# A change to a kernel

A Trainium2 kernel in Tile. Each change is traced through the code before it is run; then its result is given, and at the end why.

## The inputs

From the reference program:

~~~python
D_MODEL = 1024
BATCH = 1
SEQ = 256
DEPTH = 2
HEAD_DIM = 64
NSA_HEADS = 6
NSA_KV_GROUPS = 2
NSA_REP = NSA_HEADS // NSA_KV_GROUPS
N_BRANCH = 3
CMP_LEN = 32
CMP_STRIDE = 16
CMP_HIDDEN = 2 * HEAD_DIM
SEL_BLOCK = 64
SEL_TOP_N = 16
WINDOW = 512
NSA_Q_BLOCK = 32
MLA_HEADS = 5
MLA_Q_RANK = 256
MLA_KV_RANK = 128
MLA_NOPE_DIM = 64
MLA_ROPE_DIM = 32
MLA_V_DIM = 64
ATTN_Q_BLOCK = 128
RET_HEADS = 5
RET_CHUNK = 128
ROPE_THETA = 500000.0
PARTIAL_ROPE_DIM = HEAD_DIM // 4
RET_THETA = 10000.0
D_FF = 4 * D_MODEL
NORM_EPS = 1e-6
NEG_INF = -1e30
FORCE_SCORE = 1e9
NSA_Q_W = NSA_HEADS * HEAD_DIM
NSA_KV_W = NSA_KV_GROUPS * HEAD_DIM
NSA_GATE_W = NSA_HEADS * N_BRANCH
MLA_OUT_W = MLA_HEADS * MLA_V_DIM
RET_W = RET_HEADS * HEAD_DIM
MIX_WIDTH = NSA_Q_W + MLA_OUT_W + RET_W
IN_SIZES = (NSA_Q_W, NSA_KV_W, NSA_KV_W, NSA_KV_W, NSA_KV_W, NSA_KV_W, NSA_KV_W, NSA_GATE_W,
            MLA_Q_RANK, MLA_KV_RANK, MLA_ROPE_DIM, RET_W, RET_W, RET_W, RET_W)
def setup_inputs(seed: int = 0) -> dict:
    key = jax.random.key(seed)
    ks = jax.random.split(key, 24)
    def nrm(k, shape, scale):
        return scale * jax.random.normal(k, shape, F32)
    def gain(k, shape):
        return 1.0 + 0.02 * jax.random.normal(k, shape, F32)
    offs = jax.random.randint(ks[1], (BATCH, 1), 0, 4096)
    positions = (jnp.arange(SEQ, dtype=jnp.int32)[None, :] + offs).astype(jnp.int32)
    return {
        'x': nrm(ks[0], (BATCH, SEQ, D_MODEL), 1.0),
        'positions': positions,
        'ln1_gain': gain(ks[2], (DEPTH, D_MODEL)),
        'w_in': nrm(ks[3], (DEPTH, D_MODEL, N_IN), D_MODEL ** -0.5),
        'cmp_pos_k': nrm(ks[4], (DEPTH, CMP_LEN, HEAD_DIM), 0.1),
        'cmp_w1_k': nrm(ks[5], (DEPTH, CMP_LEN * HEAD_DIM, CMP_HIDDEN), (CMP_LEN * HEAD_DIM) ** -0.5),
        'cmp_w2_k': nrm(ks[6], (DEPTH, CMP_HIDDEN, HEAD_DIM), CMP_HIDDEN ** -0.5),
        'cmp_pos_v': nrm(ks[7], (DEPTH, CMP_LEN, HEAD_DIM), 0.1),
        'cmp_w1_v': nrm(ks[8], (DEPTH, CMP_LEN * HEAD_DIM, CMP_HIDDEN), (CMP_LEN * HEAD_DIM) ** -0.5),
        'cmp_w2_v': nrm(ks[9], (DEPTH, CMP_HIDDEN, HEAD_DIM), CMP_HIDDEN ** -0.5),
        'mla_q_norm': gain(ks[10], (DEPTH, MLA_Q_RANK)),
        'mla_w_uq': nrm(ks[11], (DEPTH, MLA_Q_RANK, MLA_HEADS * (MLA_NOPE_DIM + MLA_ROPE_DIM)), MLA_Q_RANK ** -0.5),
        'mla_kv_norm': gain(ks[12], (DEPTH, MLA_KV_RANK)),
        'mla_w_ukv': nrm(ks[13], (DEPTH, MLA_KV_RANK, MLA_HEADS * (MLA_NOPE_DIM + MLA_V_DIM)), MLA_KV_RANK ** -0.5),
        'ret_gn_gain': gain(ks[14], (DEPTH, RET_HEADS, HEAD_DIM)),
        'w_out': nrm(ks[15], (DEPTH, MIX_WIDTH, D_MODEL), MIX_WIDTH ** -0.5),
        'ln2_gain': gain(ks[16], (DEPTH, D_MODEL)),
        'w_up': nrm(ks[17], (DEPTH, D_MODEL, D_FF), D_MODEL ** -0.5),
        'w_down': nrm(ks[18], (DEPTH, D_FF, D_MODEL), D_FF ** -0.5),
        'final_gain': gain(ks[19], (D_MODEL,)),
    }
def setup_inputs(seed=0):
    import zlib
    import numpy as np
    out = dict(_drawn_inputs(seed))
    spreads = {}
    factors = {'ln1_gain': 2.82,
     'cmp_pos_k': 8.0,
     'mla_q_norm': 8.0,
     'mla_kv_norm': 8.0,
     'ret_gn_gain': 6.718,
     'final_gain': 8.054,
     'cmp_pos_v': 6.319,
     'ln2_gain': 5.424}
    for name, (base, spread) in spreads.items():
        noise = np.random.default_rng([zlib.crc32(name.encode()), seed]).standard_normal(out[name].shape)
        drawn = base * np.exp(spread * noise) if base else spread * noise
        out[name] = __import__('jax').numpy.asarray(drawn.astype(out[name].dtype))
    for name, factor in factors.items():
        out[name] = (out[name] * factor).astype(out[name].dtype)
    return out
~~~

## The kernel

This version passes the check below. Parts that the changes do not touch are left out, as marked.

~~~python
from contextlib import ExitStack
import concourse.bass as bass
import concourse.tile as tile
from concourse import mybir
from concourse._compat import with_exitstack
F32 = mybir.dt.float32
F32R = mybir.dt.float32r
I32 = mybir.dt.int32
AF = mybir.ActivationFunctionType
ALU = mybir.AluOpType
AX = mybir.AxisListType
P = 128
D = 1024
S = 256
DEPTH = 2
DFF = 4096
EPS = 1e-6
BIG = 3e38
O_Q, O_KC, O_VS, O_A, O_R = 0, 384, 768, 1152, 1586
W_A = 434
C_ID, C_INV, N_C0 = 0, 128, 176
C_TRI, C_CM, C_VALID, C_BLK, C_DEC, N_C1 = 0, 384, 416, 417, 801, 801 + 5 * 256
MAGIC = 12582912.0
PI_LO = 3.1415925
def _parts():
    import math
    from decimal import Decimal, getcontext
    getcontext().prec = 40
    two_pi = 2.0 * math.pi
    pi = Decimal("3.14159265358979323846264338327950288419716939937510")
    def cut(v, lsbs):
        out = []
        for lsb in lsbs:
            k = int(v / Decimal(lsb))
            out.append(float(Decimal(k) * Decimal(lsb)))
            v -= Decimal(k) * Decimal(lsb)
        out.append(float(v))
        return out
    big = cut(2 * pi * 2048, [4.0, 2.0 ** -10])
    small = cut(2 * pi, [2.0 ** -9, 2.0 ** -21])
    return big, small, two_pi
# ... lines 42 to 68 left out
):
    nc = tc.nc
    const = ctx.enter_context(tc.tile_pool(name="const", bufs=1))
    p1 = ctx.enter_context(tc.tile_pool(name="p1", bufs=1))
    p2 = ctx.enter_context(tc.tile_pool(name="p2", bufs=2))
    rawp = ctx.enter_context(tc.tile_pool(name="rawp", bufs=4))
    splitp = ctx.enter_context(tc.tile_pool(name="splitp", bufs=5))
    accp = ctx.enter_context(tc.tile_pool(name="accp", bufs=4, space=bass.MemoryType.PSUM))
    wkp = ctx.enter_context(tc.tile_pool(name="wkp", bufs=4, space=bass.MemoryType.PSUM))
    def acc(name):
        return accp.tile([P, 512], F32, name=name, tag="acc")
    def wk(name):
        return wkp.tile([P, 512], F32, name=name, tag="wk")
    def scr(name, shape, dtype=F32):
        return p2.tile(shape, dtype, name=name, tag="s", bufs=7)
    def prob(name, shape, dtype=F32):
        return p2.tile(shape, dtype, name=name, tag="pr", bufs=6)
    def probT(name, shape, dtype=F32):
        return p2.tile(shape, dtype, name=name, tag="pT", bufs=4)
    def split(hi, lo, src):
        nc.scalar.copy(out=hi, in_=src)
        nc.vector.tensor_sub(lo, src, hi.bitcast(F32))
    def mm3(o, a, b, start, stop):
        nc.tensor.matmul(o, a[1], b[0], start=start, stop=False)
        nc.tensor.matmul(o, a[0], b[1], start=False, stop=False)
        nc.tensor.matmul(o, a[0], b[0], start=False, stop=stop)
    def bcast_row(t, row, n):
        nc.sync.dma_start(t, row.unsqueeze(0).broadcast_to([P, n]))
    xs = const.tile([P, 2, D], F32, name="xs")
    c0s = const.tile([P, N_C0], F32, name="c0s")
    c1s = const.tile([P, N_C1], F32, name="c1s")
    pos_i = const.tile([P, 2], I32, name="pos_i")
    xv = x.rearrange("o (t p) d -> p (o t) d", p=P)
    gains = {}
    def load_gain(key, row):
        g = p2.tile([P, D], F32, name=f"gain_{key}", tag="gain", bufs=1)
        bcast_row(g, row, D)
        gains[key] = g
    nc.sync.dma_start(xs[:, 0, :], xv[:, 0, :])
    load_gain("a0", ln1_gain[0])
    nc.sync.dma_start(c0s, c0)
    nc.sync.dma_start(xs[:, 1, :], xv[:, 1, :])
    nc.sync.dma_start(pos_i, positions.rearrange("o (t p) -> p (o t)", p=P))
# ... lines 112 to 116 left out
    mhalf = const.tile([P, 16], F32, name="mhalf")
    nc.gpsimd.memset(mhalf, -0.5)
    def rsqrt(o, ms):
        n = o.shape[-1]
        nc.gpsimd.tensor_tensor(o, ms, mhalf[:, 0:n], op=ALU.pow)
    tab_c = const.tile([P, 2, 112], F32, name="tab_c")
    tab_s = const.tile([P, 2, 112], F32, name="tab_s")
    def rope_tables():
        big, small, two_pi = _parts()
        nf = 48
        pos_f = p1.tile([P, 2], F32, name="pos_f", tag="pos_f")
        nc.vector.tensor_copy(pos_f, pos_i)
        rt = p1.tile([P, 7, 2, nf], F32, name="rt", tag="mid")
        ang, k1, k2, r, u, s1, s2 = (rt[:, i] for i in range(7))
        for t in range(2):
            nc.vector.tensor_scalar(ang[:, t], c0s[:, C_INV:C_INV + nf], pos_f[:, t:t + 1], None, op0=ALU.mult)
        def rounded(o, src, period):
            nc.vector.tensor_scalar(o, src, 1.0 / period, MAGIC, op0=ALU.mult, op1=ALU.add)
            nc.vector.tensor_scalar(o, o, MAGIC, None, op0=ALU.subtract)
        def less(o, k, part, src):
            nc.vector.scalar_tensor_tensor(o, in0=k, scalar=-part, in1=src, op0=ALU.mult, op1=ALU.add)
        rounded(k1, ang, two_pi * 2048.0)
        less(r, k1, big[0], ang)
        less(r, k1, big[1], r)
        rounded(k2, r, two_pi)
        less(r, k2, small[0], r)
        less(r, k2, small[1], r)
        nc.vector.tensor_scalar(u, k2, -small[2], None, op0=ALU.mult)
        less(u, k1, big[2], u)
        nc.vector.tensor_tensor(r, r, u, op=ALU.add)
        nc.vector.tensor_scalar(r, r, PI_LO, -PI_LO, op0=ALU.min, op1=ALU.max)
        nc.scalar.activation(s1, r, AF.Sin)
        nc.scalar.activation(s2, r, AF.Sin, scale=0.5)
        nc.vector.tensor_tensor(u, s2, s2, op=ALU.mult)
        nc.vector.tensor_scalar(u, u, -2.0, 1.0, op0=ALU.mult, op1=ALU.add)
        for off, sl, n in ((0, slice(0, 16, 2), 8), (16, slice(0, 16), 16), (48, slice(16, 48), 32)):
            for half in range(2):
                dst = slice(off + half * n, off + (half + 1) * n)
                nc.vector.tensor_copy(tab_c[:, :, dst], u[:, :, sl])
                nc.vector.tensor_scalar(tab_s[:, :, dst], s1[:, :, sl], 1.0 if half else -1.0, None, op0=ALU.mult)
    def rope(eng, X, t, off, n, dst, shape):
# ... lines 158 to 160 left out
        if m * 2 * n > 160:
            A, B = scr("ropeA", [P, m * 2 * n]), scr("ropeB", [P, m * 2 * n])
        else:
            A, B = (p2.tile([P, m * 2 * n], F32, name="rope" + z, tag="rs", bufs=4) for z in "AB")
# ... lines 165 to 172 left out
        full, hf = [P, *shape, 2 * n], [P, *shape, n]
# ... lines 174 to 180 left out
    def prep(name, loads, n):
        raw = rawp.tile([P, 2048], F32, name=f"raw_{name}", tag="raw")
        for view, src in loads:
            nc.sync.dma_start(view(raw), src)
        hs, los = [], []
        h = n // 2
        for a in range(2):
            hi = splitp.tile([P, 1024], F32R, name=f"hi{a}_{name}", tag="hi")
            lo = splitp.tile([P, 1024], F32R, name=f"lo{a}_{name}", tag="lo")
            split(hi[:, 0:h], lo[:, 0:h], raw[:, a * h:(a + 1) * h])
            hs.append(hi)
            los.append(lo)
        def part(a, b):
            i = a // h
            return hs[i][:, a - i * h:b - i * h], los[i][:, a - i * h:b - i * h]
        return part
    xT = [p1.tile([P, 8, S], F32R, name=f"xT{i}", tag=f"xT{i}") for i in range(2)]
    def norm_half(t, h, gain, ss):
        sl = slice(h * 512, (h + 1) * 512)
        xg = scr("xg", [P, 512])
        nc.vector.tensor_tensor(xg, xs[:, t, sl], gain[:, sl], op=ALU.mult)
        junk = scr("junk", [P, 512])
        nc.scalar.activation(junk, xs[:, t, sl], AF.Square, scale=1.0 / 32.0, accum_out=ss[:, t, h:h + 1])
        ps = wk("ps_xT")
        for j in range(4):
            nc.tensor.transpose(ps[:, j * P:(j + 1) * P], xg[:, j * P:(j + 1) * P], ident)
        dst = (slice(None), slice(4 * h, 4 * h + 4), slice(t * P, (t + 1) * P))
        split(xT[0][dst], xT[1][dst], ps.rearrange("p (k c) -> p k c", k=4))
    def mean_sq(ms, ss, t):
        nc.vector.scalar_tensor_tensor(ms[:, t:t + 1], in0=ss[:, t, 0:1], scalar=EPS, in1=ss[:, t, 1:2],
                                       op0=ALU.add, op1=ALU.add)
    def split_mix(mixT, k0, k1, t, src, parts=slice(None)):
        dst = (parts, slice(k0, k1), slice(t * P, (t + 1) * P))
        split(mixT[0][dst], mixT[1][dst], src)
    for l in range(DEPTH):
        L = f"l{l}_"
        ss1 = p2.tile([P, 2, 2], F32, name=L + "ss1", tag="ss1")
        ms1 = p2.tile([P, 2], F32, name=L + "ms1", tag="ms1")
        rstd = p2.tile([P, 2], F32, name=L + "rstd", tag="rstd")
# ... lines 220 to 227 left out
        mixT = [p1.tile([P, 8, S], F32R, name=f"{L}mixT{i}", tag=f"mixT{i}") for i in range(2)]
        def inproj(name, col, n, evac):
            ps = [acc(f"{L}{name}{t}") for t in range(2)]
            wv = w_in[l].rearrange("(k p) n -> p k n", p=P)
            for hf in range(2):
                w = prep(f"{L}{name}{hf}", [(
                    lambda r: r[:, 0:4 * n].rearrange("p (k n) -> p k n", k=4),
                    wv[:, 4 * hf:4 * hf + 4, col:col + n])], 4 * n)
                for t in range(2):
                    for k in range(4):
                        kt = 4 * hf + k
                        tk = slice(t * P, (t + 1) * P)
                        mm3(ps[t][:, 0:n], (xT[0][:, kt, tk], xT[1][:, kt, tk]),
                            w(k * n, (k + 1) * n),
                            start=kt == 0, stop=kt == 7)
            for t in range(2):
                evac(t, ps[t][:, 0:n])
        def scaled(o, i, t):
            nc.scalar.activation(o, i, AF.Copy, scale=rstd[:, t:t + 1])
        a_sb = [None, None]
        gate1 = [None, None]
        def evac_a(t, ps):
            a_sb[t] = scr(f"{L}a{t}", [P, W_A])
            scaled(a_sb[t], ps, t)
        inproj("A", O_A, W_A, evac_a)
        if l == 0:
            rope_tables()
        nrm = p2.tile([P, 4], F32, name=L + "nrm", tag="nrm")
        nc.sync.dma_start(nrm[:, 0:2], mla_q_norm[l].rearrange("(k p) -> p k", p=P))
        nc.sync.dma_start(nrm[:, 2:3], mla_kv_norm[l].rearrange("(k p) -> p k", p=P))
        ukv = mla_w_ukv[l].rearrange("p (h z d) -> p z h d", h=5, z=2)
        mraw = rawp.tile([P, 3, 640], F32, name=L + "mraw", tag="raw")
        nc.sync.dma_start(mraw[:, 0:2, 0:480], mla_w_uq[l].rearrange("(k p) n -> p k n", p=P))
        for z in range(2):
            nc.sync.dma_start(mraw[:, 2, z * 320:(z + 1) * 320].rearrange("p (h d) -> p h d", h=5), ukv[:, z])
        uq, uk = ([splitp.tile([P, 1024], F32R, name=f"{L}{nm}{z}", tag=z) for z in ("hi", "lo")]
                  for nm in ("uq", "uk"))
        for k, n, dst in ((0, 480, [z[:, 0:480] for z in uq]), (1, 480, [z[:, 480:960] for z in uq]),
                          (2, 640, [z[:, 0:640] for z in uk])):
            nc.scalar.activation(dst[0], mraw[:, k, 0:n], AF.Copy, scale=nrm[:, k:k + 1])
            nc.vector.scalar_tensor_tensor(dst[1], in0=mraw[:, k, 0:n], scalar=nrm[:, k:k + 1],
                                           in1=dst[0].bitcast(F32), op0=ALU.mult, op1=ALU.subtract)
        if l == 0:
            nc.sync.dma_start(c1s, c1)
        qkT = p1.tile([96, 10, S], F32, name=L + "qkT", tag="big")
        vm = []
        for t in range(2):
            a = a_sb[t]
            gate1[t] = p1.tile([P, 18], F32, name=f"{L}gate{t}", tag=f"gate{t}")
# ... lines 277 to 279 left out
            ssm = p2.tile([P, 2], F32, name="ssm", tag="ssm")
            rsm = p2.tile([P, 2], F32, name="rsm", tag="rsm")
# ... lines 282 to 302 left out
            v = p1.tile([P, 5, 64], F32, name=f"{L}vm{t}", tag=f"vm{t}")
# ... lines 304 to 309 left out
            A, B = rope(nc.gpsimd, a[:, 402:434].unsqueeze(1), t, 16, 16, None, (1,))
# ... lines 311 to 321 left out
        for t in range(2):
# ... lines 323 to 325 left out
            mm_ = p2.tile([P, 5], F32, name="mla_m", tag="mla_m")
            ls = p2.tile([P, 5], F32, name="mla_l", tag="mla_l")
# ... lines 328 to 364 left out
        w1s = [rawp.tile([P, 16, P], F32, name=f"{L}w1s{z}", tag="raw") for z in range(2)]
        w2s = p1.tile([P, 2, 64], F32, name=L + "w2s", tag="w2s")
        pos_t = p1.tile([P, 2, 2, 64], F32, name=L + "pos_t", tag="pos_t")
        kT = p1.tile([P, 528], F32, name=L + "kT", tag="kT")
        T = p1.tile([P, 2, 2, S], F32, name=L + "T", tag="mid")
        for z, (pe, w1, w2) in enumerate(((cmp_pos_k, cmp_w1_k, cmp_w2_k), (cmp_pos_v, cmp_w1_v, cmp_w2_v))):
            for b in range(2):
                nc.sync.dma_start(w1s[z][b * 64:(b + 1) * 64],
                                  w1[l, b * 1024:(b + 1) * 1024].rearrange("(a d) h -> d a h", d=64))
            nc.sync.dma_start(w2s[:, z], w2[l])
            for rep in range(8):
                nc.sync.dma_start(pos_t[rep * 16:(rep + 1) * 16, z], pe[l].rearrange("(b a) d -> a b d", b=2))
        nc.gpsimd.memset(T[64:128, :, :, S - 16:S], 0.0)
        def evac_b2(t, ps):
            kc = scr(f"{L}kc{t}", [P, 3, 2, 64])
            scaled(kc.rearrange("p a g d -> p (a g d)"), ps, t)
            X = kc[:, 0:3:2, :, 0:16]
            rope(nc.gpsimd, X, t, 0, 8, X, (2, 2))
            kp = scr("kp", [P, 2, 2, 2, 64])
            for z in range(2):
                nc.gpsimd.tensor_tensor(kp[:, z], kc[:, z].unsqueeze(2).broadcast_to([P, 2, 2, 64]),
                                        pos_t[:, z].unsqueeze(1).broadcast_to([P, 2, 2, 64]), op=ALU.add)
            ps2 = wk("ps_T")
            for j in range(4):
                nc.tensor.transpose(ps2[:, j * P:(j + 1) * P],
                                    kp.rearrange("p z g b d -> p (z g) (b d)")[:, j], ident)
            pv = ps2.rearrange("p (z g c) -> p z g c", z=2, g=2)
            nc.scalar.copy(out=T[0:64, :, :, t * P:(t + 1) * P], in_=pv[0:64])
            if t == 0:
                nc.scalar.copy(out=T[64:128, :, :, 0:112], in_=pv[64:128, :, :, 16:P])
            else:
                nc.scalar.copy(out=T[64:128, :, :, 112:240], in_=pv[64:128])
            ps3 = wk("ps_ksT")
            nc.tensor.transpose(ps3[:, 0:P], kc[:, 2].rearrange("p g d -> p (g d)"), ident)
            o = P if t == 0 else 0
            nc.vector.tensor_copy(kT[:, o:o + P], ps3[:, 0:P])
        inproj("B2", O_KC, 384, evac_b2)
        psh = wk("ps_h")
        for z in range(2):
            Tz = T[:, z].rearrange("p g c -> p (g c)")
            for a in range(16):
                nc.tensor.matmul(psh[0:32, z * P:(z + 1) * P], Tz[:, a:512:16], w1s[z][:, a, :],
                                 start=a == 0, stop=a == 15)
        hs_ = p2.tile([32, 256], F32, name="h_sb", tag="h_sb", bufs=1)
# ... lines 409 to 412 left out
        hT = p2.tile([P, 64], F32, name="hT", tag="hT", bufs=1)
        g1 = p2.tile([P, 64], F32, name="g1", tag="g1", bufs=1)
        g2 = p2.tile([P, 64], F32, name="g2", tag="g2", bufs=1)
# ... lines 416 to 420 left out
        nc.scalar.activation(g2, g1, AF.Exp, scale=-2.0 * 0.7978845608028654)
# ... lines 422 to 424 left out
        gv = p2.tile([P, 2, 3, 16], F32, name="gv", tag="gv", bufs=1)
# ... lines 426 to 433 left out
        vcb = p2.tile([96, 3, 2, 64], F32, name="vcb", tag="vcb", bufs=1)
# ... lines 435 to 437 left out
        qT = p1.tile([P, 3, S], F32, name=L + "qT", tag="qT")
        kv_sb = [None, None]
        def evac_b1(t, ps):
            q = scr("q_sb", [P, 3, 2, 64])
            scaled(q.rearrange("p r g d -> p g r d"), ps.rearrange("p (g r d) -> p g r d", g=2, r=3), t)
            qv = q.rearrange("p r g d -> p (r g) d")
            rope(nc.gpsimd, qv[:, :, 0:16], t, 0, 8, qv[:, :, 0:16], (6,))
            ps2 = wk("ps_qT")
            for r in range(3):
                nc.tensor.transpose(ps2[:, r * P:(r + 1) * P], q[:, r].rearrange("p g d -> p (g d)"), ident)
            nc.vector.tensor_copy(qT[:, :, t * P:(t + 1) * P], ps2[:, 0:384].rearrange("p (r c) -> p r c", r=3))
        def evac_b3(t, ps):
            kv = p1.tile([P, 3, P], F32, name=f"{L}kv{t}", tag=f"kv{t}")
            kv_sb[t] = kv
            scaled(kv.rearrange("p a d -> p (a d)"), ps, t)
            X = kv[:, 1].rearrange("p (g d) -> p g d", g=2)[:, :, 0:16]
            rope(nc.gpsimd, X, t, 0, 8, X, (2,))
            ps2 = wk("ps_kwT")
            nc.tensor.transpose(ps2[:, 0:P], kv[:, 1], ident)
            o = 272 + t * P
            nc.vector.tensor_copy(kT[:, o:o + P], ps2[:, 0:P])
        inproj("B1", O_Q, 384, evac_b1)
        inproj("B3", O_VS, 384, evac_b3)
        for t in range(2):
            oT = acc(f"{L}oT{t}")
            Pc = p2.tile([P, 2, 3, 16], F32, name="Pc", tag="Pc")
            nk = (t + 1) * P
            oc, ow = nk, nk + 16
            for g in range(2):
                gp = slice(g * 64, (g + 1) * 64)
                ms = p2.tile([P, 3, 3], F32, name="nsa_m", tag="nsa_m")
                ls = p2.tile([P, 3, 3], F32, name="nsa_l", tag="nsa_l")
# ... lines 470 to 519 left out
            pcT = p2.tile([96, P], F32, name="pcT", tag="pcT")
# ... lines 521 to 525 left out
        gng = p1.tile([P, 320], F32, name=L + "gng", tag="gng")
        bcast_row(gng, ret_gn_gain[l].rearrange("h d -> (h d)"), 320)
        rq, rk, rv, gs = [None] * 2, [None] * 2, [None] * 2, [None] * 2
        rT = p1.tile([P, 6, S], F32, name=L + "rT", tag="mid")
        def evac_rope(lst, nm, eng):
            def f(t, ps):
                z = scr(f"{L}{nm}{t}", [P, 5, 64])
                scaled(z.rearrange("p h d -> p (h d)"), ps, t)
                rope(eng, z, t, 48, 32, z, (5,))
                lst[t] = z.rearrange("p h d -> p (h d)")
            return f
        def evac_v(t, ps):
            rv[t] = p1.tile([P, 352], F32, name=f"{L}rv{t}", tag=f"rv{t}")
            nc.gpsimd.memset(rv[t][:, 320:352], 0.0)
            scaled(rv[t][:, 0:320], ps, t)
        def evac_g(t, ps):
            e = scr("r_e", [P, 320])
            s = p1.tile([P, 320], F32, name=f"{L}gs{t}", tag=f"gs{t}")
            scaled(s, ps, t)
            nc.gpsimd.tensor_scalar(e, s, -80.0, None, op0=ALU.max)
            nc.scalar.activation(e, e, AF.Exp, scale=-1.0)
            nc.gpsimd.tensor_scalar(e, e, 1.0, None, op0=ALU.add)
            nc.vector.reciprocal(e, e)
            nc.gpsimd.tensor_tensor(s, s, gng, op=ALU.mult)
            nc.gpsimd.tensor_tensor(s, s, e, op=ALU.mult)
            gs[t] = s
        inproj("rq", O_R, 320, evac_rope(rq, "rq", nc.vector))
        inproj("rk", O_R + 320, 320, evac_rope(rk, "rk", nc.vector))
        inproj("rg", O_R + 960, 320, evac_g)
        inproj("rv", O_R + 640, 320, evac_v)
# ... lines 556 to 565 left out
        sT = p1.tile([P, 5, 384], F32, name=L + "sT", tag="big")
# ... lines 567 to 574 left out
        for t in range(2):
# ... lines 576 to 584 left out
            mu = p2.tile([P, 5], F32, name="mu", tag="mu")
            var = p2.tile([P, 5], F32, name="var", tag="var")
# ... lines 587 to 606 left out
        load_gain(f"b{l}", ln2_gain[l])
        ss2 = p2.tile([P, 2, 2], F32, name=L + "ss2", tag="ss2")
        ms2 = p2.tile([P, 2], F32, name=L + "ms2", tag="ms2")
        rs2 = p2.tile([P, 2], F32, name=L + "rs2", tag="rs2")
        wo = w_out[l]
        won = wo[0:384].rearrange("(g r d) n -> g d r n", g=2, r=3)
        def v3(r_, ps_=slice(None), a=0, b=2):
            return r_.rearrange("p (k n) -> p k n", k=2)[ps_, a:b]
        units = [
            ((3, 4), [(lambda r_: v3(r_), wo[384:640].rearrange("(k p) n -> p k n", p=P))]),
            ((0, 1), [(lambda r_: v3(r_, slice(0, 64)), won[0][:, 0:2]),
                      (lambda r_: v3(r_, slice(64, 128)), won[1][:, 0:2])]),
            ((2, 5), [(lambda r_: v3(r_, slice(0, 64), 0, 1), won[0][:, 2:3]),
                      (lambda r_: v3(r_, slice(64, 128), 0, 1), won[1][:, 2:3]),
                      (lambda r_: v3(r_, slice(None), 1, 2), wo[640:768].unsqueeze(1))]),
            ((6, 7), [(lambda r_: v3(r_), wo[768:1024].rearrange("(k p) n -> p k n", p=P))]),
        ]
        po = [[acc(f"{L}po{t}{h}") for h in range(2)] for t in range(2)]
        ws = [prep(f"{L}wo{i}", ld, 2048) for i, (_, ld) in enumerate(units)]
        def outproj(us, t):
            for h in range(2):
                for u in us:
                    for j, kt in enumerate(units[u][0]):
                        tk = slice(t * P, (t + 1) * P)
                        sl = (j * 1024 + h * 512, j * 1024 + (h + 1) * 512)
                        mm3(po[t][h], [m[:, kt, tk] for m in mixT], ws[u](*sl),
                            start=u == 0 and j == 0, stop=u == 3 and j == 1)
        for t in range(2):
            outproj((0,), t)
        for t in range(2):
            outproj((1,), t)
        for t in range(2):
            outproj((2, 3), t)
# ... lines 640 to 646 left out
        if l + 1 < DEPTH:
            load_gain(f"a{l + 1}", ln1_gain[l + 1])
        else:
            load_gain("f", final_gain)
        pd = [[acc(f"{L}pd{t}{h}") for h in range(2)] for t in range(2)]
        wuv = w_up[l].rearrange("(k p) n -> p k n", p=P)
        wdv = w_down[l].rearrange("(k p) n -> p k n", p=P)
        NU = DFF // 256
        def up(c):
            w = prep(f"{L}wu{c}", [(lambda r_: r_.rearrange("p (k n) -> p k n", k=8),
                                    wuv[:, :, c * 256:(c + 1) * 256])], 2048)
            ps = wk("ps_up")
            for k in range(8):
                for j in range(2):
                    mm3(ps[:, j * S:(j + 1) * S], w(k * 256 + j * P, k * 256 + (j + 1) * P),
                        (xT[0][:, k, :], xT[1][:, k, :]), start=k == 0 and j == 0, stop=k == 7 and j == 1)
            r = prob("u_r", [P, 512])
            u = prob("u_u", [P, 512])
            uh = probT("u_h", [P, 512], F32R)
            ul = probT("u_l", [P, 512], F32R)
            nc.scalar.activation(r, ps, AF.Relu)
            nc.scalar.activation(uh, r, AF.Square)
            nc.vector.tensor_tensor(u, r, r, op=ALU.mult)
            nc.vector.tensor_sub(ul, u, uh.bitcast(F32))
            return uh, ul
        def down(c, us):
            w = prep(f"{L}wd{c}", [(lambda r_: v3(r_), wdv[:, 2 * c:2 * c + 2])], 2048)
            for t in range(2):
                for h in range(2):
                    for j in range(2):
                        sl = (j * 1024 + h * 512, j * 1024 + (h + 1) * 512)
                        mm3(pd[t][h], [z[:, j * S + t * P:j * S + (t + 1) * P] for z in us], w(*sl),
                            start=c == 0 and j == 0, stop=c == NU - 1 and j == 1)
        us = up(0)
# ... lines 681 to 684 left out
        ss_next = p2.tile([P, 2, 2], F32, name=L + "ssn", tag="ss1")
# ... lines 686 to 697 left out
    msf = p2.tile([P, 2], F32, name="msf", tag="ms1")
    rsf = p2.tile([P, 2], F32, name="rsf", tag="rstd")
# ... lines 700 to 708 left out
_INS = ['x', 'positions', 'ln1_gain', 'w_in', 'cmp_pos_k', 'cmp_w1_k', 'cmp_w2_k', 'cmp_pos_v', 'cmp_w1_v',
        'cmp_w2_v', 'mla_q_norm', 'mla_w_uq', 'mla_kv_norm', 'mla_w_ukv', 'ret_gn_gain', 'w_out', 'ln2_gain',
        'w_up', 'w_down', 'final_gain']
_OUTS = [((1, 256, 1024), 'float32')]
# ... lines 713 to 721 left out
    c1 = np.zeros((P, N_C1), np.float32)
# ... lines 723 to 736 left out
    key = np.arange(P)[:, None]
# ... lines 738 to 742 left out
def kernel(**inputs):
# ... lines 744 to 752 left out
    for name, a in named.items():
        arrays[name] = a
        args.append(nc.dram_tensor(name, a.shape, _mybir.dt.from_np(a.dtype), kind="ExternalInput").ap())
    for i, (shape, dtype) in enumerate(_OUTS):
        dt = _mybir.dt.from_np(_np.dtype(dtype))
        args.append(nc.dram_tensor(f"out_{i}_dram", shape, dt, kind="ExternalOutput").ap())
# ... lines 759 to 763 left out
~~~

## The check

Each version is built for the chip and then run in the instruction-level simulator with its race detector on. The run must end, and the outputs must be finite and agree with the reference within bounds. A version can fail by a data race, a semaphore race, a deadlock, NaN or inf, wrong values, a read of memory that it has not written, or a refusal by the build. The simulator fills memory that was never written with NaN and refuses most reads of bytes that still belong to an earlier tile. Tile gives a tile its slot at its first write; tiles of one tag take their slots in the order in which the code first writes them, while other ready work may be reordered; a deadlock over slots is found when the kernel is built.

## Change 1, to the kernel above

~~~diff
--- before.py
+++ after.py
@@ -20,6 +20,7 @@
 W_A = 434
 C_ID, C_INV, N_C0 = 0, 128, 176
 C_TRI, C_CM, C_VALID, C_BLK, C_DEC, N_C1 = 0, 384, 416, 417, 801, 801 + 5 * 256
+RAW, SPL, LOAD_AHEAD, SPLIT_AHEAD = 6, 6, 12, 4
 MAGIC = 12582912.0
 PI_LO = 3.1415925
 def _parts():
@@ -71,8 +72,8 @@
     const = ctx.enter_context(tc.tile_pool(name="const", bufs=1))
     p1 = ctx.enter_context(tc.tile_pool(name="p1", bufs=1))
     p2 = ctx.enter_context(tc.tile_pool(name="p2", bufs=2))
-    rawp = ctx.enter_context(tc.tile_pool(name="rawp", bufs=4))
-    splitp = ctx.enter_context(tc.tile_pool(name="splitp", bufs=5))
+    rawp = ctx.enter_context(tc.tile_pool(name="rawp", bufs=RAW))
+    splitp = ctx.enter_context(tc.tile_pool(name="splitp", bufs=SPL))
     accp = ctx.enter_context(tc.tile_pool(name="accp", bufs=4, space=bass.MemoryType.PSUM))
     wkp = ctx.enter_context(tc.tile_pool(name="wkp", bufs=4, space=bass.MemoryType.PSUM))
     def acc(name):
@@ -104,11 +105,21 @@
         g = p2.tile([P, D], F32, name=f"gain_{key}", tag="gain", bufs=1)
         bcast_row(g, row, D)
         gains[key] = g
-    nc.sync.dma_start(xs[:, 0, :], xv[:, 0, :])
-    load_gain("a0", ln1_gain[0])
+    g0 = p2.tile([1, D], F32, name="g0", tag="gain", bufs=1)
+    ones = const.tile([1, P], F32, name="ones")
+    nc.vector.memset(ones, 1.0)
+    nc.sync.dma_start(g0, ln1_gain[0:1, :])
+    nc.sync.dma_start(xs[:, 0, 0:512], xv[:, 0, 0:512])
     nc.sync.dma_start(c0s, c0)
-    nc.sync.dma_start(xs[:, 1, :], xv[:, 1, :])
-    nc.sync.dma_start(pos_i, positions.rearrange("o (t p) -> p (o t)", p=P))
+    nc.sync.dma_start(xs[:, 0, 512:D], xv[:, 0, 512:D])
+    def late_start():
+        nc.sync.dma_start(xs[:, 1, :], xv[:, 1, :])
+    def later_start():
+        nc.sync.dma_start(pos_i, positions.rearrange("o (t p) -> p (o t)", p=P))
+    gp0 = [acc(f"gp{h}") for h in range(2)]
+    for h in range(2):
+        nc.tensor.matmul(gp0[h], ones, g0[:, h * 512:(h + 1) * 512], start=True, stop=True)
+    gains["a0"] = gp0
     ident = c0s[:, C_ID:C_ID + P]
     tri = c1s[:, C_TRI:C_TRI + 384]
     valid = c1s[:, C_VALID:C_VALID + 1]
@@ -178,27 +189,179 @@
         if dst is not None:
             eng.tensor_tensor(dst, Av, Bv, op=ALU.add)
         return A, B
-    def prep(name, loads, n):
-        raw = rawp.tile([P, 2048], F32, name=f"raw_{name}", tag="raw")
-        for view, src in loads:
-            nc.sync.dma_start(view(raw), src)
-        hs, los = [], []
-        h = n // 2
-        for a in range(2):
-            hi = splitp.tile([P, 1024], F32R, name=f"hi{a}_{name}", tag="hi")
-            lo = splitp.tile([P, 1024], F32R, name=f"lo{a}_{name}", tag="lo")
-            split(hi[:, 0:h], lo[:, 0:h], raw[:, a * h:(a + 1) * h])
-            hs.append(hi)
-            los.append(lo)
-        def part(a, b):
-            i = a // h
-            return hs[i][:, a - i * h:b - i * h], los[i][:, a - i * h:b - i * h]
-        return part
+    class Stream:
+        def __init__(self):
+            self.units, self.index, self.loaded, self.done = [], {}, 0, 0
+        def add(self, key, load, split_=None):
+            self.index[key] = len(self.units)
+            self.units.append([load, split_, None, None])
+        def get(self, key):
+            i = self.index[key]
+            n = len(self.units)
+            while self.loaded < min(n, i + LOAD_AHEAD + 1):
+                u = self.units[self.loaded]
+                u[2] = u[0]()
+                self.loaded += 1
+                self.split_to(min(i + SPLIT_AHEAD + 1, self.loaded))
+            self.split_to(min(i + SPLIT_AHEAD + 1, self.loaded))
+            u = self.units[i]
+            return u[3] if u[1] else u[2]
+        def split_to(self, n):
+            while self.done < n:
+                u = self.units[self.done]
+                if u[1]:
+                    u[3] = u[1](u[2])
+                self.done += 1
+    W = Stream()
+    def raw_tile(name):
+        return rawp.tile([P, 1024], F32, name="raw_" + name, tag="raw")
+    def hilo(name):
+        return [splitp.tile([P, 1024], F32R, name=f"{z}_{name}", tag=z) for z in ("hi", "lo")]
+    def add_unit(key, pieces, n):
+        name = "_".join(str(z) for z in key)
+        def load():
+            raw = raw_tile(name)
+            for view, src in pieces:
+                nc.sync.dma_start(view(raw), src)
+            return raw
+        def split_(raw):
+            p = hilo(name)
+            split(p[0][:, 0:n], p[1][:, 0:n], raw[:, 0:n])
+            return p
+        W.add(key, load, split_)
+    def rows(ap, k):
+        return ap.rearrange("(k p) n -> p k n", p=P)[:, k]
+    KSETS = {320: ((0, 1, 2), (3, 4, 5), (6, 7)), 384: ((0, 1), (2, 3), (4, 5), (6, 7))}
+    KSETS[W_A] = KSETS[384]
+    CHUNKS = {"A": (O_A, W_A), "B2": (O_KC, 384), "B1": (O_Q, 384), "B3": (O_VS, 384), "rq": (O_R, 320),
+              "rk": (O_R + 320, 320), "rv": (O_R + 640, 320), "rg": (O_R + 960, 320)}
+    KORDER = (3, 4, 0, 1, 2, 5, 6, 7)
+    NU = DFF // 256
+    side = {}
+    def add_chunk(l, name, end=None, first=0):
+        col, n = CHUNKS[name]
+        wv = w_in[l].rearrange("(k p) n -> p k n", p=P)
+        for i, ks in list(enumerate(KSETS[n]))[first:end]:
+            m = len(ks)
+            add_unit((l, name, i), [(lambda r_, m=m, n=n: r_[:, 0:m * n].rearrange("p (k n) -> p k n", k=m),
+                                     wv[:, ks[0]:ks[-1] + 1, col:col + n])], m * n)
+    def add_side(l, name, f):
+        def load():
+            side[l, name] = f()
+        W.add((l, name), load)
+    def add_mla(l):
+        def small():
+            nrm = p2.tile([P, 4], F32, name=f"l{l}_nrm", tag="nrm")
+            nc.sync.dma_start(nrm[:, 0:2], mla_q_norm[l].rearrange("(k p) -> p k", p=P))
+            nc.sync.dma_start(nrm[:, 2:3], mla_kv_norm[l].rearrange("(k p) -> p k", p=P))
+            return nrm
+        add_side(l, "nrm", small)
+        def load_uq():
+            raw = raw_tile(f"uq{l}")
+            nc.sync.dma_start(raw[:, 0:960].rearrange("p (k n) -> p k n", k=2),
+                              mla_w_uq[l].rearrange("(k p) n -> p k n", p=P))
+            return raw
+        def load_uk():
+            raw = raw_tile(f"uk{l}")
+            ukv = mla_w_ukv[l].rearrange("p (h z d) -> p z h d", h=5, z=2)
+            for z in range(2):
+                nc.sync.dma_start(raw[:, z * 320:(z + 1) * 320].rearrange("p (h d) -> p h d", h=5), ukv[:, z])
+            return raw
+        def split_gain(name, parts):
+            def f(raw):
+                p = hilo(name)
+                nrm = side[l, "nrm"]
+                for k, a, b in parts:
+                    g = nrm[:, k:k + 1]
+                    nc.scalar.activation(p[0][:, a:b], raw[:, a:b], AF.Copy, scale=g)
+                    nc.vector.scalar_tensor_tensor(p[1][:, a:b], in0=raw[:, a:b], scalar=g,
+                                                   in1=p[0][:, a:b].bitcast(F32), op0=ALU.mult, op1=ALU.subtract)
+                return p
+            return f
+        W.add((l, "uq"), load_uq, split_gain(f"uq{l}", ((0, 0, 480), (1, 480, 960))))
+        W.add((l, "uk"), load_uk, split_gain(f"uk{l}", ((2, 0, 640),)))
+    def add_cmp(l):
+        def small():
+            w2s = p1.tile([P, 2, 64], F32, name=f"l{l}_w2s", tag="w2s")
+            pos_t = p1.tile([P, 2, 2, 64], F32, name=f"l{l}_pos_t", tag="pos_t")
+            for z, (pe, w2) in enumerate(((cmp_pos_k, cmp_w2_k), (cmp_pos_v, cmp_w2_v))):
+                nc.sync.dma_start(w2s[:, z], w2[l])
+                for rep in range(8):
+                    nc.sync.dma_start(pos_t[rep * 16:(rep + 1) * 16, z], pe[l].rearrange("(b a) d -> a b d", b=2))
+            return w2s, pos_t
+        add_side(l, "cmp", small)
+    def add_w1(l):
+        for z, w1 in enumerate((cmp_w1_k, cmp_w1_v)):
+            for i in range(2):
+                def load(z=z, w1=w1, i=i):
+                    raw = raw_tile(f"w1_{l}{z}{i}")
+                    for b in range(2):
+                        nc.sync.dma_start(
+                            raw[b * 64:(b + 1) * 64].rearrange("p (a h) -> p a h", a=8),
+                            w1[l, b * 1024 + i * 512:b * 1024 + (i + 1) * 512].rearrange("(a d) h -> d a h", d=64))
+                    return raw
+                W.add((l, "w1", z, i), load)
+    def add_out(l):
+        wo = w_out[l]
+        for kt in KORDER:
+            if kt < 3:
+                pieces = [(lambda r_, g=g: r_[g * 64:(g + 1) * 64], wo[g * 192 + kt * 64:g * 192 + (kt + 1) * 64])
+                          for g in range(2)]
+            else:
+                pieces = [(lambda r_: r_, wo[kt * P:(kt + 1) * P])]
+            add_unit((l, "wo", kt), pieces, 1024)
+    def add_up(l, c):
+        wuv = w_up[l].rearrange("(k p) n -> p k n", p=P)
+        for i in range(2):
+            add_unit((l, "wu", c, i), [(lambda r_: r_.rearrange("p (k n) -> p k n", k=4),
+                                        wuv[:, 4 * i:4 * i + 4, c * 256:(c + 1) * 256])], 1024)
+    def add_down(l, c):
+        for j in range(2):
+            add_unit((l, "wd", c, j), [(lambda r_: r_, w_down[l][(2 * c + j) * P:(2 * c + j + 1) * P])], 1024)
+    def gain_unit(l, key, row):
+        add_side(l, "gain_" + key, lambda: load_gain(key, row))
+    def gng_load(l):
+        gng = p1.tile([P, 320], F32, name=f"l{l}_gng", tag="gng")
+        bcast_row(gng, ret_gn_gain[l].rearrange("h d -> (h d)"), 320)
+        return gng
+    for l in range(DEPTH):
+        if l == 0:
+            add_chunk(l, "A", 1)
+            W.add("x1", late_start)
+            add_chunk(l, "A", 4, 1)
+            W.add("pos", later_start)
+        else:
+            add_chunk(l, "A")
+        add_mla(l)
+        add_chunk(l, "B2")
+        add_cmp(l)
+        if l == 0:
+            W.add("c1", lambda: nc.sync.dma_start(c1s, c1) and None)
+        add_chunk(l, "B1")
+        add_w1(l)
+        add_chunk(l, "B3")
+        add_chunk(l, "rq")
+        add_chunk(l, "rk")
+        add_side(l, "gng", lambda l=l: gng_load(l))
+        add_chunk(l, "rg")
+        add_chunk(l, "rv")
+        gain_unit(l, f"b{l}", ln2_gain[l])
+        add_out(l)
+        add_up(l, 0)
+        if l + 1 < DEPTH:
+            gain_unit(l, f"a{l + 1}", ln1_gain[l + 1])
+        else:
+            gain_unit(l, "f", final_gain)
+        for c in range(NU):
+            if c + 1 < NU:
+                add_up(l, c + 1)
+            add_down(l, c)
     xT = [p1.tile([P, 8, S], F32R, name=f"xT{i}", tag=f"xT{i}") for i in range(2)]
     def norm_half(t, h, gain, ss):
         sl = slice(h * 512, (h + 1) * 512)
         xg = scr("xg", [P, 512])
-        nc.vector.tensor_tensor(xg, xs[:, t, sl], gain[:, sl], op=ALU.mult)
+        gh = gain[h] if isinstance(gain, list) else gain[:, sl]
+        nc.vector.tensor_tensor(xg, xs[:, t, sl], gh, op=ALU.mult)
         junk = scr("junk", [P, 512])
         nc.scalar.activation(junk, xs[:, t, sl], AF.Square, scale=1.0 / 32.0, accum_out=ss[:, t, h:h + 1])
         ps = wk("ps_xT")
@@ -226,20 +389,16 @@
             mean_sq(ms1, ss1, t)
             rsqrt(rstd[:, t:t + 1], ms1[:, t:t + 1])
         mixT = [p1.tile([P, 8, S], F32R, name=f"{L}mixT{i}", tag=f"mixT{i}") for i in range(2)]
-        def inproj(name, col, n, evac):
+        def inproj(name, evac):
+            n = CHUNKS[name][1]
             ps = [acc(f"{L}{name}{t}") for t in range(2)]
-            wv = w_in[l].rearrange("(k p) n -> p k n", p=P)
-            for hf in range(2):
-                w = prep(f"{L}{name}{hf}", [(
-                    lambda r: r[:, 0:4 * n].rearrange("p (k n) -> p k n", k=4),
-                    wv[:, 4 * hf:4 * hf + 4, col:col + n])], 4 * n)
+            for i, ks in enumerate(KSETS[n]):
+                w = W.get((l, name, i))
                 for t in range(2):
-                    for k in range(4):
-                        kt = 4 * hf + k
-                        tk = slice(t * P, (t + 1) * P)
+                    tk = slice(t * P, (t + 1) * P)
+                    for j, kt in enumerate(ks):
                         mm3(ps[t][:, 0:n], (xT[0][:, kt, tk], xT[1][:, kt, tk]),
-                            w(k * n, (k + 1) * n),
-                            start=kt == 0, stop=kt == 7)
+                            [z[:, j * n:(j + 1) * n] for z in w], start=kt == 0, stop=kt == 7)
             for t in range(2):
                 evac(t, ps[t][:, 0:n])
         def scaled(o, i, t):
@@ -249,26 +408,10 @@
         def evac_a(t, ps):
             a_sb[t] = scr(f"{L}a{t}", [P, W_A])
             scaled(a_sb[t], ps, t)
-        inproj("A", O_A, W_A, evac_a)
+        inproj("A", evac_a)
         if l == 0:
             rope_tables()
-        nrm = p2.tile([P, 4], F32, name=L + "nrm", tag="nrm")
-        nc.sync.dma_start(nrm[:, 0:2], mla_q_norm[l].rearrange("(k p) -> p k", p=P))
-        nc.sync.dma_start(nrm[:, 2:3], mla_kv_norm[l].rearrange("(k p) -> p k", p=P))
-        ukv = mla_w_ukv[l].rearrange("p (h z d) -> p z h d", h=5, z=2)
-        mraw = rawp.tile([P, 3, 640], F32, name=L + "mraw", tag="raw")
-        nc.sync.dma_start(mraw[:, 0:2, 0:480], mla_w_uq[l].rearrange("(k p) n -> p k n", p=P))
-        for z in range(2):
-            nc.sync.dma_start(mraw[:, 2, z * 320:(z + 1) * 320].rearrange("p (h d) -> p h d", h=5), ukv[:, z])
-        uq, uk = ([splitp.tile([P, 1024], F32R, name=f"{L}{nm}{z}", tag=z) for z in ("hi", "lo")]
-                  for nm in ("uq", "uk"))
-        for k, n, dst in ((0, 480, [z[:, 0:480] for z in uq]), (1, 480, [z[:, 480:960] for z in uq]),
-                          (2, 640, [z[:, 0:640] for z in uk])):
-            nc.scalar.activation(dst[0], mraw[:, k, 0:n], AF.Copy, scale=nrm[:, k:k + 1])
-            nc.vector.scalar_tensor_tensor(dst[1], in0=mraw[:, k, 0:n], scalar=nrm[:, k:k + 1],
-                                           in1=dst[0].bitcast(F32), op0=ALU.mult, op1=ALU.subtract)
-        if l == 0:
-            nc.sync.dma_start(c1s, c1)
+        uq, uk = W.get((l, "uq")), W.get((l, "uk"))
         qkT = p1.tile([96, 10, S], F32, name=L + "qkT", tag="big")
         vm = []
         for t in range(2):
@@ -362,18 +505,10 @@
                         n += 1
             split_mix(mixT, 3, 5, t, om[:, 0:256].rearrange("p (k c) -> p k c", k=2))
             split_mix(mixT, 5, 6, t, om[0:64, 256:384].unsqueeze(1), slice(0, 64))
-        w1s = [rawp.tile([P, 16, P], F32, name=f"{L}w1s{z}", tag="raw") for z in range(2)]
-        w2s = p1.tile([P, 2, 64], F32, name=L + "w2s", tag="w2s")
-        pos_t = p1.tile([P, 2, 2, 64], F32, name=L + "pos_t", tag="pos_t")
+        W.get((l, "cmp"))
+        w2s, pos_t = side[l, "cmp"]
         kT = p1.tile([P, 528], F32, name=L + "kT", tag="kT")
         T = p1.tile([P, 2, 2, S], F32, name=L + "T", tag="mid")
-        for z, (pe, w1, w2) in enumerate(((cmp_pos_k, cmp_w1_k, cmp_w2_k), (cmp_pos_v, cmp_w1_v, cmp_w2_v))):
-            for b in range(2):
-                nc.sync.dma_start(w1s[z][b * 64:(b + 1) * 64],
-                                  w1[l, b * 1024:(b + 1) * 1024].rearrange("(a d) h -> d a h", d=64))
-            nc.sync.dma_start(w2s[:, z], w2[l])
-            for rep in range(8):
-                nc.sync.dma_start(pos_t[rep * 16:(rep + 1) * 16, z], pe[l].rearrange("(b a) d -> a b d", b=2))
         nc.gpsimd.memset(T[64:128, :, :, S - 16:S], 0.0)
         def evac_b2(t, ps):
             kc = scr(f"{L}kc{t}", [P, 3, 2, 64])
@@ -398,12 +533,13 @@
             nc.tensor.transpose(ps3[:, 0:P], kc[:, 2].rearrange("p g d -> p (g d)"), ident)
             o = P if t == 0 else 0
             nc.vector.tensor_copy(kT[:, o:o + P], ps3[:, 0:P])
-        inproj("B2", O_KC, 384, evac_b2)
+        inproj("B2", evac_b2)
         psh = wk("ps_h")
         for z in range(2):
             Tz = T[:, z].rearrange("p g c -> p (g c)")
             for a in range(16):
-                nc.tensor.matmul(psh[0:32, z * P:(z + 1) * P], Tz[:, a:512:16], w1s[z][:, a, :],
+                w1 = W.get((l, "w1", z, a // 8))[:, (a % 8) * P:(a % 8 + 1) * P]
+                nc.tensor.matmul(psh[0:32, z * P:(z + 1) * P], Tz[:, a:512:16], w1,
                                  start=a == 0, stop=a == 15)
         hs_ = p2.tile([32, 256], F32, name="h_sb", tag="h_sb", bufs=1)
         nc.scalar.copy(out=hs_, in_=psh[0:32, 0:256])
@@ -456,8 +592,8 @@
             nc.tensor.transpose(ps2[:, 0:P], kv[:, 1], ident)
             o = 272 + t * P
             nc.vector.tensor_copy(kT[:, o:o + P], ps2[:, 0:P])
-        inproj("B1", O_Q, 384, evac_b1)
-        inproj("B3", O_VS, 384, evac_b3)
+        inproj("B1", evac_b1)
+        inproj("B3", evac_b3)
         for t in range(2):
             oT = acc(f"{L}oT{t}")
             Pc = p2.tile([P, 2, 3, 16], F32, name="Pc", tag="Pc")
@@ -523,8 +659,6 @@
                 nc.tensor.matmul(oT[:, r * P:(r + 1) * P], vcb[:, r].rearrange("p g d -> p (g d)"), pcT,
                                  start=False, stop=r == 2)
             split_mix(mixT, 0, 3, t, oT[:, 0:384].rearrange("p (k c) -> p k c", k=3))
-        gng = p1.tile([P, 320], F32, name=L + "gng", tag="gng")
-        bcast_row(gng, ret_gn_gain[l].rearrange("h d -> (h d)"), 320)
         rq, rk, rv, gs = [None] * 2, [None] * 2, [None] * 2, [None] * 2
         rT = p1.tile([P, 6, S], F32, name=L + "rT", tag="mid")
         def evac_rope(lst, nm, eng):
@@ -546,13 +680,13 @@
             nc.scalar.activation(e, e, AF.Exp, scale=-1.0)
             nc.gpsimd.tensor_scalar(e, e, 1.0, None, op0=ALU.add)
             nc.vector.reciprocal(e, e)
-            nc.gpsimd.tensor_tensor(s, s, gng, op=ALU.mult)
+            nc.gpsimd.tensor_tensor(s, s, side[l, "gng"], op=ALU.mult)
             nc.gpsimd.tensor_tensor(s, s, e, op=ALU.mult)
             gs[t] = s
-        inproj("rq", O_R, 320, evac_rope(rq, "rq", nc.vector))
-        inproj("rk", O_R + 320, 320, evac_rope(rk, "rk", nc.vector))
-        inproj("rg", O_R + 960, 320, evac_g)
-        inproj("rv", O_R + 640, 320, evac_v)
+        inproj("rq", evac_rope(rq, "rq", nc.vector))
+        inproj("rk", evac_rope(rk, "rk", nc.vector))
+        inproj("rg", evac_g)
+        inproj("rv", evac_v)
         for t in range(2):
             ps = wk("ps_rT")
             for j, (src, o) in enumerate(((rq, 0), (rq, P), (rk, 0), (rk, P))):
@@ -604,39 +738,19 @@
                 nc.tensor.transpose(ps[:, j * P:(j + 1) * P], on[:, j * P:(j + 1) * P], ident)
             split_mix(mixT, 5, 6, t, ps[64:128, 0:P].unsqueeze(1), slice(64, 128))
             split_mix(mixT, 6, 8, t, ps[:, P:384].rearrange("p (k c) -> p k c", k=2))
-        load_gain(f"b{l}", ln2_gain[l])
         ss2 = p2.tile([P, 2, 2], F32, name=L + "ss2", tag="ss2")
         ms2 = p2.tile([P, 2], F32, name=L + "ms2", tag="ms2")
         rs2 = p2.tile([P, 2], F32, name=L + "rs2", tag="rs2")
-        wo = w_out[l]
-        won = wo[0:384].rearrange("(g r d) n -> g d r n", g=2, r=3)
-        def v3(r_, ps_=slice(None), a=0, b=2):
-            return r_.rearrange("p (k n) -> p k n", k=2)[ps_, a:b]
-        units = [
-            ((3, 4), [(lambda r_: v3(r_), wo[384:640].rearrange("(k p) n -> p k n", p=P))]),
-            ((0, 1), [(lambda r_: v3(r_, slice(0, 64)), won[0][:, 0:2]),
-                      (lambda r_: v3(r_, slice(64, 128)), won[1][:, 0:2])]),
-            ((2, 5), [(lambda r_: v3(r_, slice(0, 64), 0, 1), won[0][:, 2:3]),
-                      (lambda r_: v3(r_, slice(64, 128), 0, 1), won[1][:, 2:3]),
-                      (lambda r_: v3(r_, slice(None), 1, 2), wo[640:768].unsqueeze(1))]),
-            ((6, 7), [(lambda r_: v3(r_), wo[768:1024].rearrange("(k p) n -> p k n", p=P))]),
-        ]
         po = [[acc(f"{L}po{t}{h}") for h in range(2)] for t in range(2)]
-        ws = [prep(f"{L}wo{i}", ld, 2048) for i, (_, ld) in enumerate(units)]
-        def outproj(us, t):
+        def outproj(kts, t):
             for h in range(2):
-                for u in us:
-                    for j, kt in enumerate(units[u][0]):
-                        tk = slice(t * P, (t + 1) * P)
-                        sl = (j * 1024 + h * 512, j * 1024 + (h + 1) * 512)
-                        mm3(po[t][h], [m[:, kt, tk] for m in mixT], ws[u](*sl),
-                            start=u == 0 and j == 0, stop=u == 3 and j == 1)
-        for t in range(2):
-            outproj((0,), t)
-        for t in range(2):
-            outproj((1,), t)
-        for t in range(2):
-            outproj((2, 3), t)
+                for kt in kts:
+                    w = W.get((l, "wo", kt))
+                    mm3(po[t][h], [m[:, kt, t * P:(t + 1) * P] for m in mixT],
+                        [z[:, h * 512:(h + 1) * 512] for z in w], start=kt == KORDER[0], stop=kt == KORDER[-1])
+        for kts in ((3,), (4,), (0,), (1,), (2, 5, 6, 7)):
+            for t in range(2):
+                outproj(kts, t)
         for t in range(2):
             for h in range(2):
                 sl = slice(h * 512, (h + 1) * 512)
@@ -644,22 +758,15 @@
                 norm_half(t, h, gains[f"b{l}"], ss2)
             mean_sq(ms2, ss2, t)
             nc.vector.reciprocal(rs2[:, t:t + 1], ms2[:, t:t + 1])
-        if l + 1 < DEPTH:
-            load_gain(f"a{l + 1}", ln1_gain[l + 1])
-        else:
-            load_gain("f", final_gain)
         pd = [[acc(f"{L}pd{t}{h}") for h in range(2)] for t in range(2)]
-        wuv = w_up[l].rearrange("(k p) n -> p k n", p=P)
-        wdv = w_down[l].rearrange("(k p) n -> p k n", p=P)
-        NU = DFF // 256
         def up(c):
-            w = prep(f"{L}wu{c}", [(lambda r_: r_.rearrange("p (k n) -> p k n", k=8),
-                                    wuv[:, :, c * 256:(c + 1) * 256])], 2048)
             ps = wk("ps_up")
             for k in range(8):
+                w = W.get((l, "wu", c, k // 4))
                 for j in range(2):
-                    mm3(ps[:, j * S:(j + 1) * S], w(k * 256 + j * P, k * 256 + (j + 1) * P),
-                        (xT[0][:, k, :], xT[1][:, k, :]), start=k == 0 and j == 0, stop=k == 7 and j == 1)
+                    o = (k % 4) * 256 + j * P
+                    mm3(ps[:, j * S:(j + 1) * S], [z[:, o:o + P] for z in w], (xT[0][:, k, :], xT[1][:, k, :]),
+                        start=k == 0 and j == 0, stop=k == 7 and j == 1)
             r = prob("u_r", [P, 512])
             u = prob("u_u", [P, 512])
             uh = probT("u_h", [P, 512], F32R)
@@ -670,12 +777,12 @@
             nc.vector.tensor_sub(ul, u, uh.bitcast(F32))
             return uh, ul
         def down(c, us):
-            w = prep(f"{L}wd{c}", [(lambda r_: v3(r_), wdv[:, 2 * c:2 * c + 2])], 2048)
+            w = [W.get((l, "wd", c, j)) for j in range(2)]
             for t in range(2):
                 for h in range(2):
                     for j in range(2):
-                        sl = (j * 1024 + h * 512, j * 1024 + (h + 1) * 512)
-                        mm3(pd[t][h], [z[:, j * S + t * P:j * S + (t + 1) * P] for z in us], w(*sl),
+                        mm3(pd[t][h], [z[:, j * S + t * P:j * S + (t + 1) * P] for z in us],
+                            [z[:, h * 512:(h + 1) * 512] for z in w[j]],
                             start=c == 0 and j == 0, stop=c == NU - 1 and j == 1)
         us = up(0)
         for c in range(NU):
~~~

### Trace

1. The diff, in order.
- Constants `RAW, SPL, LOAD_AHEAD, SPLIT_AHEAD = 6, 6, 12, 4`; tags "raw", "hi" and "lo" now have 6 slots each.
- Start of kernel: gain row `g0` [1, D] in tag "gain", `ones`, and two matmuls into `acc` tiles `gp0`. The `xs[:, 0]` load is cut in two; the `xs[:, 1]` and `pos_i` loads move into `late_start` and `later_start`.
- `prep` is replaced by class `Stream`, object `W`, and the `add_*` functions; raw tiles shrink from 2048 to 1024 columns.
- `norm_half` takes a list of PSUM gains.
- `inproj`, uq/uk, cmp, w1, gng, wo, wu, wd and gains are now fetched through `W.get` or `side`.

2. Gain broadcast. `nc.tensor.matmul(gp0[h], ones, g0[:, h * 512:(h + 1) * 512], start=True, stop=True)` contracts one partition: [1,128].T @ [1,512] gives [128,512] fp32, one 2 KiB bank. `ones` is written by `memset`, and `g0` by its DMA, both earlier in the code. In `norm_half`, `tensor_tensor(xg, xs[:, t, sl], gh)` has one SBUF and one PSUM input. The Trainium skill's page "PSUM — Partial Sum Buffer" allows VectorE at most one PSUM tensor input, so it is legal. `gp0` takes 2 of the 4 "acc" slots; `inproj("A")` takes the other two. Closed.

3. Stream indices for layer 0, from the `add_*` calls: A_0 = 0, x1 = 1, A_1..A_3 = 2..4, pos = 5, nrm = 6, uq = 7, uk = 8, B2 = 9..12, cmp = 13, c1 = 14, B1 = 15..18, w1 = 19..22, B3 = 23..26. Nothing is loaded when a unit is added: `self.units.append([load, split_, None, None])` only stores the function. A load is traced only by `u[2] = u[0]()` inside `get`.

4. Who calls `get` first? Between the stream's construction and the layer body, the printed code defines `norm_half`, `mean_sq` and `split_mix`, then enters `for l in range(DEPTH)`. The first printed call is `w = W.get((l, name, i))` in `inproj`, reached by `inproj("A", evac_a)`. At that call i = 0, so units 0 to 12 are loaded, and unit 1 runs `nc.sync.dma_start(xs[:, 1, :], xv[:, 1, :])`.

5. Is `xs[:, 1]` read before that call? `inproj("A")` multiplies `xT[0][:, kt, tk]` for t = 0 and t = 1. The only printed writer of `xT` is `split(xT[0][dst], xT[1][dst], ...)` in `norm_half`, with `dst` ending in `slice(t * P, (t + 1) * P)`. Layer 0's calls of it lie in the left-out lines 220 to 227, just before `mean_sq(ms1, ss1, t)` and `rsqrt(...)`, which are printed as context.
Could those lines contain a `get`? They come from the old kernel, where neither `W` nor `Stream` exists, and the hunks leave them as they were. Could they skip t = 1? Then the old `inproj("A")` would read half of `xT` unwritten, and the old kernel passes. So `norm_half(1, h, ...)` is traced before any `get`.

6. That call runs `nc.vector.tensor_tensor(xg, xs[:, t, sl], gh, op=ALU.mult)` and `nc.scalar.activation(junk, xs[:, t, sl], AF.Square, ...)` with t = 1. Writers of `xs` traced so far are `xs[:, 0, 0:512]` and `xs[:, 0, 512:D]`. Both cover row 0 only, bytes 0 to 4095 of each partition; row 1 is bytes 4096 to 8191.
Can Tile put the later DMA first? Dependencies are recorded in trace order: a read traced before a write makes the write wait for the read. The DMA of x1 is therefore ordered after both reads. The old code issued `nc.sync.dma_start(xs[:, 1, :], xv[:, 1, :])` at the start, which made it a read after a write.
Finding: layer 0 reads 4 KiB per partition of `xs` that nothing has written, on every schedule.

7. Which label does that meet? `xs` is a `const` tile with one slot, allotted at the row 0 write, so no earlier tile's data is there. The bytes were never written, and the simulator has NaN in them. The immediate event is a read of memory never written; NaN in `xg`, `ss1` and `xT` would be its consequence.

8. `pos_i`: its DMA is unit 5, traced at the first `get`; its reader `nc.vector.tensor_copy(pos_f, pos_i)` is in `rope_tables()`, after `inproj("A")`. Written first. `c1s`, unit 14, is never fetched by key, but `get((l, "uk"))` loads up to unit 20, before the attention loops that use `tri`. Closed.

9. Slots of "hi" in layer 0, where consumption differs from stream order: w1 is consumed before B1. With six slots, the order is uq, uk, B2_0..3, B1_0..3, B3_0..3. `get` of unit 21 splits up to 25 = B3_2, which needs B1_0's slot, freed by matmuls traced later.
Does this lock? B3_2's split waits, but `nc.scalar.copy(out=hs_, in_=psh[0:32, 0:256])` does not use that slot and may be scheduled ahead of it as ready work. The w1 units have no split, so their matmuls do not need "hi". B1_0..3 are already split and can run. No cycle follows from the printed lines, though the margin depends on reordering.

10. Slots of "raw": loads run 12 ahead with 6 slots, in stream order. Raw tiles with a split are freed by it; the w1 tiles are freed by the `psh` matmuls, whose T comes from B2, earlier in the stream. a1's DMA waits for b0's readers, which need only units that stand before a1. No cycle.

11. Indices. KSETS[384] covers kt 0..7 in pairs, with 2 × 434 = 868 columns at most; KSETS[320] has 3 × 320 = 960; both fit 1024. w1 piece i takes rows b*1024 + i*512, eight blocks of 64, matching `(a % 8) * P` and `a // 8`. KORDER starts with kt 3 and ends with 7, as the outproj groups do. These are consistent.

12. Weighing. The unwritten `xs[:, 1]` is certain on every schedule and comes in the first normalisation. The possible slot stall in step 9 would be found when the kernel is built, but is not established. The forecast is a read of never-written memory. The main uncertainty is whether it is reported as the NaN it produces.

Verdict before the run: it reads memory that it has not written, or goes out of bounds (chance of passing: 4 in 100).

### Result

The version read memory that it had not written, or went out of bounds.

~~~text
RuntimeError: Attempt to read data for sbuf tensor xs_76 (id: 6) accessed memory that's uninitialized
~~~

## Trying a fix

Steps 4 to 6 found this fault: `xs_76` is the tile `xs`, whose row 1 is read before unit 1 is traced. The repair must trace `late_start` before layer 0's normalisation; a `get` of unit 0 before the layer loop does so and keeps the load behind `A_0`.

~~~diff
--- before.py
+++ after.py
@@ -376,4 +376,5 @@
         dst = (parts, slice(k0, k1), slice(t * P, (t + 1) * P))
         split(mixT[0][dst], mixT[1][dst], src)
+    W.get((0, "A", 0))
     for l in range(DEPTH):
         L = f"l{l}_"
~~~

The early `get` traces units 0 to 12, so the write of `xs[:, 1, :]` precedes its reads. It creates ten raw tiles for six slots, but the four `A` splits traced with them free the four slots needed; only four "hi" and "lo" tiles are taken. The later `get` of unit 0 adds nothing. What remains is another fault hidden so far. Chance of passing: 83 in 100.

The patched version passed the check.

The pass confirms that tracing `late_start` before layer 0's normalisation is enough; the patched version was not run on a chip. The patch cures the fault and keeps the stream. It gives up some tracing order: the loads of units 0 to 12 and the splits of `A_0` to `A_3` are now traced ahead of that normalisation. A direct `nc.sync.dma_start(xs[:, 1, :], xv[:, 1, :])` at the start should also do, without the deferral; it was not run.

## Why change 1 failed

The rule is from the code and the message: a read traced before the first write of its bytes finds nothing there, and Tile then makes that write wait for the read. The old kernel was protected by issuing the row 1 load at the start.

The message does not name the instruction; the `gh` multiply or the `AF.Square` activation in `norm_half` is likely.

A chip would be harmed too (not run): `xT` for rows 128 to 255 of the sequence would come from leftover SBUF bytes.

The trace in hindsight. Step 6 decided it, on the order found in steps 4 and 5, and holds. Recounted, the indices in step 3, the 4096 bytes in step 6, B3_2 reusing B1_0's slot in step 9, and the 868 and 960 columns in step 11 all hold.

Steps 5 and 6 rest on left-out calls of `norm_half`, inferred from the printed reader of `xT`; the message confirms the tile. Step 9 left a slot stall open, resting on a guess about reordering. The patched version has the same stream order, slots and look-ahead, and it was built and ran, so no deadlock follows there.

To carry over. When a load moves into a lazy queue, find the first call that makes the queue trace that load and check that it is traced before the first read of the loaded bytes, including reads inside helpers called earlier.
